# A change to a kernel

A Trainium2 kernel in Tile. Each change is traced through the code before it is run; then its result is given, and at the end why.

## The inputs

From the reference program:

~~~python
D_MODEL = 1024
BATCH = 1
SEQ = 1024
DEPTH = 1
DEC_BATCH = 8
DEC_SEQ = 1
PAST_LEN = 2048
PAGE_SIZE = 128
WINDOW = 128
ATT_BLOCK = 128
HEAD_DIM = 64
N_Q_HEADS = 8
N_KV_HEADS = 2
GQA_GROUP = N_Q_HEADS // N_KV_HEADS
ATT_WIDTH = N_Q_HEADS * HEAD_DIM
KV_WIDTH = N_KV_HEADS * HEAD_DIM
N_BUCKETS = 32
MAX_DISTANCE = WINDOW
M_HEADS = 4
M_DV = (D_MODEL // 2) // M_HEADS
M_DK = M_DV // 2
M_WIDTH = M_HEADS * M_DV
M_QK_WIDTH = M_HEADS * M_DK
MLSTM_CHUNK = 64
D_FF = -(-8 * D_MODEL // (3 * 256)) * 256
N_IN = ATT_WIDTH + 2 * KV_WIDTH + 2 * M_QK_WIDTH + 2 * M_WIDTH + 2 * M_HEADS + 2 * D_MODEL
EPS = 1e-6
NEG = -1e30
kernel_name = 'hybrid_swa_sink_mlstm_decoder_step'
_drawn_inputs = setup_inputs
def setup_inputs(seed: int = 0) -> dict:
    key = jax.random.key(seed)
    ks = jax.random.split(key, 24)
    f32 = jnp.float32
    def nrm(k, shape, scale):
        return scale * jax.random.normal(k, shape, f32)
    win_buf = min(WINDOW, PAST_LEN)
    b_if = jnp.stack([nrm(ks[9], (DEPTH, M_HEADS), 0.1),
                      jnp.linspace(3.0, 6.0, M_HEADS)[None, :] + nrm(ks[10], (DEPTH, M_HEADS), 0.1)], axis=1)
    return {
        'x_prompt': nrm(ks[0], (BATCH, SEQ, D_MODEL), 1.0),
        'x_sample': nrm(ks[1], (DEC_BATCH, DEC_SEQ, D_MODEL), 1.0),
        'cache_k_win': nrm(ks[2], (DEPTH, DEC_BATCH, win_buf, N_KV_HEADS, HEAD_DIM), 1.0),
        'cache_v_win': nrm(ks[3], (DEPTH, DEC_BATCH, win_buf, N_KV_HEADS, HEAD_DIM), 1.0),
        'state_mlstm_C': nrm(ks[4], (DEPTH, DEC_BATCH, M_HEADS, M_DV, M_DK), 0.1),
        'state_mlstm_n': nrm(ks[5], (DEPTH, DEC_BATCH, M_HEADS, M_DK), 0.1),
        'state_mlstm_m': nrm(ks[6], (DEPTH, DEC_BATCH, M_HEADS), 1.0),
        'rel_bias': nrm(ks[7], (N_BUCKETS, N_Q_HEADS), 0.1),
        'w_in': nrm(ks[8], (DEPTH, D_MODEL, N_IN), D_MODEL ** -0.5),
        'b_if': b_if,
        'sinks': nrm(ks[11], (DEPTH, N_Q_HEADS), 0.5),
        'g_attn_norm': 1.0 + nrm(ks[12], (DEPTH, D_MODEL), 0.05),
        'g_head': 1.0 + nrm(ks[13], (DEPTH, M_WIDTH), 0.05),
        'w_att_out': nrm(ks[14], (DEPTH, ATT_WIDTH, D_MODEL), ATT_WIDTH ** -0.5),
        'w_mlstm_out': nrm(ks[15], (DEPTH, M_WIDTH, D_MODEL), M_WIDTH ** -0.5),
        'w_out': nrm(ks[16], (DEPTH, D_MODEL, D_MODEL), D_MODEL ** -0.5),
        'g_ffn_norm': 1.0 + nrm(ks[17], (DEPTH, D_MODEL), 0.05),
        'w_gate': nrm(ks[18], (DEPTH, D_MODEL, D_FF), D_MODEL ** -0.5),
        'w_up': nrm(ks[19], (DEPTH, D_MODEL, D_FF), D_MODEL ** -0.5),
        'w_down': nrm(ks[20], (DEPTH, D_FF, D_MODEL), D_FF ** -0.5),
        'g_final': 1.0 + nrm(ks[21], (D_MODEL,), 0.05),
    }
def setup_inputs(seed=0):
    import zlib
    import numpy as np
    out = dict(_drawn_inputs(seed))
    spreads = {}
    factors = {'rel_bias': 7.089, 'sinks': 8.0, 'g_head': 3.493}
    for name, (base, spread) in spreads.items():
        noise = np.random.default_rng([zlib.crc32(name.encode()), seed]).standard_normal(out[name].shape)
        drawn = base * np.exp(spread * noise) if base else spread * noise
        out[name] = __import__('jax').numpy.asarray(drawn.astype(out[name].dtype))
    for name, factor in factors.items():
        out[name] = (out[name] * factor).astype(out[name].dtype)
    return out
~~~

## The kernel

This version passes the check below. Parts that the changes do not touch are left out, as marked.

~~~python
import math
from contextlib import ExitStack
import numpy as np
import concourse.bass as bass
import concourse.tile as tile
from concourse import mybir
from concourse._compat import with_exitstack
F32 = mybir.dt.float32
F32R = mybir.dt.float32r
BF16 = mybir.dt.bfloat16
AF = mybir.ActivationFunctionType
ALU = mybir.AluOpType
AX = mybir.AxisListType
PSUM = bass.MemoryType.PSUM
DRAM = bass.MemoryType.DRAM
P = 128
D = 1024
NP = 1024
NS = 8
NT = NP + NS
CW = 344
NCH = 3
CHUNKS = (0, 344), (344, 688), (688, 1032)
KD = D // P
NB = NP // P
DFF = 2816
NEG = -1e30
EPS = 1e-6
PARTS = [5, 5, 5, 5, 2]
FIRST = 4
MS = (11, 2, 6)
AS = (6, 4, 2, 1, 2, 1)
ROWS = 8
PER_M = 4.85
Z_OFF = [0, 1, 2, 2, 3, 4, 0]
LAST = (4, 5)
WARM = (17, 3, 3, 4)
START = 4
PER_A = 2.7
AHEAD = 1
LEAD = 1
A_OFF = [0, 2, 3]
EVERY = (2, 2)
ET = mybir.EngineType
IN_ORDER = (ET.PE, ET.SP, ET.Pool)
C_Q, C_K, C_V, C_MQ, C_MK, C_MV, C_O, C_I, C_GA, C_GM = (
    0, 512, 640, 768, 1024, 1280, 1792, 2304, 2312, 3336)
def _bucket(dist):
    n = np.maximum(dist, 0)
    nf = np.maximum(n, 1).astype(np.float32)
    big = 16 + (np.log(nf / np.float32(16)) / np.float32(math.log(8.0)) * np.float32(16)).astype(np.int32)
    return np.where(n < 16, n, np.minimum(big, 31))
# ... lines 53 to 69 left out
def decoder_step(ctx, tc, x_prompt, x_sample, cache_k, cache_v, st_c, st_n, st_m, rel_bias, w_in, b_if, sinks,
                 g_attn, g_head, w_att, w_ml, w_out, g_ffn, w_gate, w_up, w_down, g_final, c0, c1,
                 y_prompt, y_sample, p_kw, p_vw, p_c, p_n, p_m, s_kw, s_vw, s_c, s_n, s_m):
    nc = tc.nc
    pe, act, dve, pool, sp = nc.tensor, nc.scalar, nc.vector, nc.gpsimd, nc.sync
    kp = ctx.enter_context(tc.tile_pool(name="kp", bufs=1))
    up = ctx.enter_context(tc.tile_pool(name="up", bufs=20))
    hp = ctx.enter_context(tc.tile_pool(name="hp", bufs=4))
    tp = ctx.enter_context(tc.tile_pool(name="tp", bufs=11))
    wp = ctx.enter_context(tc.tile_pool(name="wp", bufs=2))
    mp = ctx.enter_context(tc.tile_pool(name="mp", bufs=2))
    pg = ctx.enter_context(tc.tile_pool(name="pg", bufs=3, space=PSUM))
    pa = ctx.enter_context(tc.tile_pool(name="pa", bufs=3, space=PSUM))
    pt = ctx.enter_context(tc.tile_pool(name="pt", bufs=2, space=PSUM))
    dp = ctx.enter_context(tc.tile_pool(name="dp", bufs=1, space=DRAM))
    def U(name, dt=F32, shape=None):
        return up.tile(shape or [P, NT], dt, tag="u", name=name)
    def T(name, shape, dt=F32):
        return tp.tile(shape, dt, tag="t", name=name)
    def S(name, shape, bufs=None):
        return mp.tile(shape, F32, tag="s_" + name, name=name, **({"bufs": bufs} if bufs else {}))
    def ps_g(name):
        return pg.tile([P, 512], F32, tag="g", name=name)
    def ps_a(name):
        return pa.tile([P, 512], F32, tag="a", name=name)
    def ps_t(name):
        return pt.tile([P, 512], F32, tag="t", name=name)
    def tt(eng, out, a, b, op):
        return eng.tensor_tensor(out=out, in0=a, in1=b, op=op)
    x_tok = [x_prompt[0, t * P:(t + 1) * P, :] for t in range(NB)] + [x_sample.rearrange("b s d -> (b s) d")]
    rows = [P] * NB + [NS]
    xs = []
    cst = kp.tile([P, 512], F32, name="cst")
    graw = kp.tile([12, P], F32, name="graw")
    ident, maskT, ones, grp4 = (cst[:, i * 128:(i + 1) * 128] for i in range(4))
    nhalf = kp.tile([P, 4], F32, name="nhalf")
    dve.memset(nhalf, -0.5)
    warm = kp.tile([P, 1], F32, name="warm")
    dve.memset(warm, 0.0)
    act.dma_start(cst[:, 0:P], c0[:, 0:P])
    act.activation(warm, warm, AF.Exp)
    gbc = U("gbc", shape=[P, D])
    act.dma_start(gbc, g_attn[0].partition_broadcast(P))
    wz = kp.tile([P, 512], BF16, name="wz")
    dve.memset(wz, 0.0)
    wps = ps_g("warm")
    def keep_warm(n):
        for _ in range(n):
            pe.matmul(wps, wz[:, 0:P], wz, start=True, stop=True)
    keep_warm(WARM[0])
    def x_load(t):
        xt = U(f"x{t}", shape=[P, D])
        sp.dma_start(xt[0:rows[t], :], x_tok[t])
        xs.append(xt)
    class Slice:
        def __init__(self, name, nk, srcs, width=P):
            self.name, self.nk, self.srcs, self.width = name, nk, srcs, width
        def view(self, t):
            return t[:, 0:self.nk * self.width].rearrange("p (k c) -> p k c", c=self.width)
        own = False
        def load(self):
            self.st = U("ws_" + self.name, shape=[P, 8 * P]) if self.own else wp.tile([P, 8 * P], F32, tag="ws", name="ws_" + self.name)
            for dst, src in self.srcs:
                sp.dma_start(dst(self.view(self.st)), src)
        def parts(self):
            if self.own:
                return [U(n + self.name, F32R, [P, 8 * P]) for n in ("wh_", "wl_")]
            return [wp.tile([P, 8 * P], F32R, tag=n, name=n + "_" + self.name) for n in ("wh", "wl")]
        def split(self):
            hi, lo = self.parts()
            n = self.nk * self.width
            m = 1 if n < 1024 else 2
            for i in range(m):
                ns = slice(i * n // m, (i + 1) * n // m)
                split(hi[:, ns], lo[:, ns], self.st[:, ns])
            self.w = self.view(hi), self.view(lo)
    whole = lambda t: t
    def wcols(w, r0, nk, c, name, width=P):
        return Slice(name, nk, [(whole, w[r0:r0 + nk * P, c:c + width].rearrange("(k p) c -> p k c", p=P))], width=width)
    def gemm(ps, w, rhs, cs, tick=None):
# ... lines 150 to 164 left out
    def split(hi, lo, src):
        act.activation(hi, src, AF.Copy)
        tt(dve, lo, src, hi.bitcast(F32), ALU.subtract)
    wi = w_in[0]
    def head_slice(base, name):
        return wcols(wi, 0, KD, base, name)
    def q_slice(i):
        def src(kv):
            a = C_Q + kv * 256 + i * 64
            return wi[:, a:a + 64].rearrange("(k p) c -> p k c", p=P)
        return Slice(f"q{i}", KD, [(lambda t: t[:, :, 0:64], src(0)), (lambda t: t[:, :, 64:128], src(1))])
    class GateSlice(Slice):
        def __init__(self):
            Slice.__init__(self, "if", KD, [(whole, wi[:, C_I:C_I + 8].rearrange("(k p) c -> p k c", p=P))], width=8)
        def split(self):
            big, hi = self.parts()
            pool.memset(big.bitcast(F32), 0.0)
            split(hi[:, 0:64], hi[:, 64:128], self.st[:, 0:64])
            big = big.rearrange("p (k c) -> p k c", c=P)
            for q in range(4):
                pool.tensor_copy(big[:, :, 32 * q:32 * q + 4],
                                hi[:, 64 * (q // 2):64 * (q // 2) + 64].rearrange("p (k c) -> p k c", c=8)[:, :, 4 * (q % 2):4 * (q % 2) + 4].bitcast(F32))
            self.w = (big,)
    def att_slice(j):
        def src(kv):
            return w_att[0][kv * 256:kv * 256 + 256, j * P:(j + 1) * P].rearrange("(i d) c -> d i c", d=64)
        return Slice(f"wa{j}", 4, [(lambda t: t[0:64], src(0)), (lambda t: t[64:128], src(1))])
    class Side:
        def __init__(self):
            self.gens = []
        def add(self, *g):
            self.gens.extend(g)
        def step(self, n):
            while n > 0 and self.gens:
                try:
                    next(self.gens[0])
                    n -= 1
                except StopIteration:
                    self.gens.pop(0)
        def drain(self):
            self.step(1 << 30)
# ... lines 206 to 208 left out
    def main_line(f, *a):
        n = len(nc.cur_bb.bb.instructions)
        f(*a)
        line.update(range(n, len(nc.cur_bb.bb.instructions)))
    class Tile:
        def __init__(self, prods, evac, per=0.0, before=None, pre=None):
            self.prods, self.evac, self.per, self.before, self.pre = prods, evac, per, before, pre
# ... lines 216 to 244 left out
        side.add(skewed([(t,) for t in range(3, NB + 1)], [norm_a, norm_b, norm_t, norm_c], [0, 1, 2, 3]), small_loads())
# ... lines 246 to 259 left out
            def tick():
                acc[0] += rate
                if acc[0] >= 1.0 - 1e-9:
                    acc[0] -= 1.0
                    side.step(1)
# ... lines 265 to 282 left out
    def call(f, *a):
        f(*a)
        yield
    def rstd(v):
        dve.tensor_scalar(v, v, 1.0 / D, EPS, op0=ALU.mult, op1=ALU.add)
        tt(pool, v, v, nhalf[0:v.shape[0], 0:v.shape[1]], ALU.pow)
    hhw = [hp.tile([P, 4, NT], F32R, tag="h", name=f"hh{g}") for g in range(2)]
    hlw = [hp.tile([P, 4, NT], F32R, tag="h", name=f"hl{g}") for g in range(2)]
    h = [(hhw[k // 4][:, k % 4, :], hlw[k // 4][:, k % 4, :]) for k in range(KD)]
    tiles, jobs, tail = [], [], []
    def norm_a(t):
        n = rows[t]
        ss = S("xss", [P, 1], 4)
        jk = T(f"xq{t}", [P, D], BF16)
        act.activation(jk[0:n, :], xs[t][0:n, :], AF.Square, accum_out=ss[0:n, :])
        rstd(ss[0:n, :])
        xs[t] = (xs[t], ss)
    def norm_b(t, _=None):
        n = rows[t]
        xt, ss = xs[t]
        dve.scalar_tensor_tensor(out=xt[0:n, :], in0=xt[0:n, :], scalar=ss[0:n, 0:1], in1=gbc[0:n, :], op0=ALU.mult, op1=ALU.mult)
    def norm_t(t, _=None):
        n = rows[t]
        xt = xs[t][0]
        vs = []
        for g in range(2):
            tps = (ps_t if t % 2 else ps_a)(f"xT{t}_{g}")
            v = tps.rearrange("p (k t) -> p k t", k=4)[:, :, 0:n]
            for j in range(4):
                pe.transpose(v[:, j], xt[0:n, (4 * g + j) * P:(4 * g + j + 1) * P], ident[0:n, 0:n])
            vs.append(v)
        return vs
    def norm_c(t, vs):
        ts_ = slice(t * P, t * P + rows[t])
        for g in range(2):
            split(hhw[g][:, :, ts_], hlw[g][:, :, ts_], vs[g])
    gcol = kp.tile([P, 12], F32, name="gcol")
    def gcol_job():
        gps = ps_t("gps")
        pe.transpose(gps[:, 0:12], graw, ident[0:12, 0:12])
        dve.tensor_copy(gcol, gps[:, 0:12])
        yield
    gb = kp.tile([P, 1], F32, name="gb")
# ... lines 326 to 329 left out
    def if_evac(c, ps):
        cs = slice(*CHUNKS[c])
        n = cs.stop - cs.start
        t = T(f"ifb{c}", [P, n])
        act.activation(t[0:4, :], ps[64:68, 0:n], AF.Identity, bias=gb[64:68, :])
        act.activation(t[32:36, :], ps[96:100, 0:n], AF.Identity, bias=gb[96:100, :])
        tt(dve, igr[0:4, cs], ps[0:4, 0:n], t[0:4, :], ALU.add)
        tt(dve, ra[32:36, cs], ps[32:36, 0:n], t[32:36, :], ALU.add)
# ... lines 338 to 340 left out
    def gate_rows():
# ... lines 342 to 354 left out
        dve.tensor_tensor_scan(mr[h4, 0:NP], lfr[h4, 0:NP], igr[h4, 0:NP], 0.0, op0=ALU.add, op1=ALU.max)
        sp.dma_start(p_m[0, 0, :].rearrange("(h o) -> h o", o=1), mr[h4, NP - 1:NP])
        mprev = kp.tile([4, 8], F32, name="mprev")
        dve.memset(mprev[:, 0:1], 0.0)
# ... lines 359 to 363 left out
        bme = kp.tile([4, 8], F32, name="bme")
# ... lines 365 to 373 left out
        dec = kp.tile([4, 8], F32, name="dec")
        tt(dve, dec, mprev, bme, ALU.add)
        act.activation(dec, dec, AF.Exp)
        d_bm = dp.tile([4, NP], F32, name="d_bm")
        d_dec = dp.tile([4, 8], F32, name="d_dec")
        pool.dma_start(d_bm, bm[h4, 0:NP])
        pool.dma_start(d_dec, dec)
        d_int = dp.tile([4, NP], F32, name="d_int")
        pool.dma_start(d_int, rw[64:68, 0:NP])
        decc = kp.tile([P, 2, 8], F32, name="decc")
        for j in range(2):
            for u in range(2):
                pool.dma_start(decc[64 * u:64 * u + 64, j, :], d_dec[2 * j + u:2 * j + u + 1, :].to_broadcast([64, 8]))
        yield
        cols = kp.tile([P, NB, 4, 4], F32, name="cols")
        for g in range(2):
            ps = ps_t(f"mc{g}")
            for j in range(4):
                pe.transpose(ps[:, j * P:(j + 1) * P], rw[:, (4 * g + j) * P:(4 * g + j + 1) * P], ident)
            for j in range(4):
                dve.tensor_copy(cols[:, 4 * g + j], ps[:, j * P:(j + 1) * P].rearrange("p (q r) -> p q r", r=32)[:, :, 0:4])
        ps3 = ps_t("sp3")
        pe.transpose(ps3[0:NS, 0:4], igr[0:4, NP:NT], ident[0:4, 0:4])
        pe.transpose(ps3[0:NS, 4:8], lfr[0:4, NP:NT], ident[0:4, 0:4])
        gs = kp.tile([NS, 8], F32, name="gs")
        act.copy(gs, ps3[0:NS, 0:8])
        yield d_bm, decc, cols, gs, d_int
    hm = [U(f"hm{j}") for j in range(4)]
    cst_c = [kp.tile([P, P + 1], F32, name=f"cst{j}") for j in range(2)]
    ahead = {}
    def mlstm_z(c):
        if c in ahead:
            return ahead.pop(c)
        t0 = slice(c * P, (c + 1) * P)
        bmb = T(f"bmb{c}", [P, 4, P])
        sp.dma_start(bmb, rows_out[0][:, t0].partition_broadcast(P))
        kq = T(f"kq{c}", [P, 4, P])
        if c > 0:
            iv = rows_out[4].rearrange("(j u) t -> u j t", u=2)[:, :, t0]
            for u in range(2):
                sp.dma_start(kq[64 * u:64 * u + 64, 2:4, :], iv[u].unsqueeze(0).to_broadcast([64, 2, P]))
        return bmb, kq
    def mlstm_w(c, st):
        bmb, kq = st
        t0 = slice(c * P, (c + 1) * P)
        col = rows_out[2][:, c]
        main_line(tt, dve, bmb, bmb, maskT.unsqueeze(1).to_broadcast([P, 4, P]), ALU.add)
        for hd in range(4):
            act.activation(bmb[:, hd, :], bmb[:, hd, :], AF.Exp, bias=col[:, 0, hd:hd + 1])
        if c > 0:
            for j in range(2):
                main_line(tt, dve, kq[:, 2 + j, :], kq[:, 2 + j, :], mq[j][:, t0], ALU.mult)
        return bmb, kq, col
    def mlstm_a(c, st):
        bmb, kq, col = st
        t0 = slice(c * P, (c + 1) * P)
        va = T(f"va{c}", [P, 4, P + 1])
        dve.memset(va[:, :, P:P + 1], 1.0)
        bm2 = bmb.rearrange("p (j u) t -> p u j t", u=2)
        for u in range(2):
            o = 64 * u
            sps = ps_a(f"ms{c}_{u}")
            for j in range(2):
                pe.matmul(sps[:, j * P:(j + 1) * P], mk[j][o:o + 64, t0], mq[j][o:o + 64, t0], start=True, stop=True)
            tt(dve, bm2[:, u], bm2[:, u], sps[:, 0:256].rearrange("p (j t) -> p j t", t=P), ALU.mult)
        vps = ps_t(f"mvt{c}")
        for hd in range(4):
            pe.transpose(vps[:, hd * P:(hd + 1) * P], mv[hd][:, t0], ident)
        act.copy(va[:, :, 0:P], vps.rearrange("p (h v) -> p h v", v=P))
        kps = ps_t(f"mkt{c}")
        for j in range(2):
            pe.transpose(kps[:, j * P:(j + 1) * P], mk[j][:, t0], ident)
        kw = kq[:, 0:2, :].rearrange("p a (b d) -> p (a b) d", d=64)
        tt(dve, kw, kps[:, 0:256].rearrange("p (h d) -> p h d", d=64), col[:, 1, :].unsqueeze(2).to_broadcast([P, 4, 64]), ALU.mult)
        return bmb, va, kq, kw, col
    def mlstm_b(c, st):
        bmb, va, kq, kw, col = st
        num = T(f"num{c}", [P, 2, 2, P + 1])
        for u in range(2):
            yps = ps_a(f"my{c}_{u}")
            o = slice(64 * u, 64 * u + 64)
            for j in range(2):
                v = slice(j * 129, (j + 1) * 129)
                pe.matmul(yps[:, v], bmb[:, 2 * j + u, :], va[:, 2 * j + u, :], start=True, stop=(c == 0))
                if c > 0:
                    pe.matmul(yps[:, v], kq[o, 2 + j, :], cst_c[j][o, :], start=False, stop=True)
            act.copy(num[:, :, u, :], yps[:, 0:258].rearrange("p (j v) -> p j v", v=129))
        return num.rearrange("p j u v -> p (j u) v"), va, kw, col
    def mlstm_u(c, st):
        num, va, kw, col = st
        ps = ps_a(f"mu{c}")
        for j in range(2):
            ups = ps[:, j * 129:(j + 1) * 129]
            for u in range(2):
                pe.matmul(ups[64 * u:64 * u + 64, :], kw[:, 2 * j + u, :], va[:, 2 * j + u, :], start=True, stop=True)
        for j in range(2):
            ups = ps[:, j * 129:(j + 1) * 129]
            if c == 0:
                dve.tensor_copy(cst_c[j], ups)
            else:
                dve.scalar_tensor_tensor(out=cst_c[j], in0=cst_c[j], scalar=rows_out[1][:, j, c:c + 1], in1=ups,
                                         op0=ALU.mult, op1=ALU.add)
        return num, col
    def mlstm_c(c, st):
        num, col = st
        rd = S("mrd", [P, 4])
        dve.scalar_tensor_tensor(out=rd, in0=num[:, :, P], scalar=-1.0, in1=num[:, :, P], op0=ALU.mult, op1=ALU.max)
        tt(dve, rd, rd, col[:, 3, :], ALU.max)
        dve.reciprocal(out=rd, in_=rd)
        sq = S("msq", [P, 4])
        jk = mp.tile([P, P], BF16, tag="s_jk", name=f"mj{c}")
        for hd in range(4):
            act.activation(jk, num[:, hd, 0:P], AF.Square, scale=rd[:, hd:hd + 1], accum_out=sq[:, hd:hd + 1])
        dve.tensor_scalar(sq, sq, 1.0 / P, EPS, op0=ALU.mult, op1=ALU.add)
        tt(pool, sq, sq, nhalf, ALU.pow)
        tt(dve, rd, rd, sq, ALU.mult)
        for hd in range(4):
            dve.tensor_scalar(num[:, hd, 0:P], num[:, hd, 0:P], rd[:, hd:hd + 1], None, op0=ALU.mult)
        return num
    def mlstm_d(c, num):
        t0 = slice(c * P, (c + 1) * P)
        hps = ps_t(f"mh{c}")
        for hd in range(4):
            pe.transpose(hps[:, hd * P:(hd + 1) * P], num[:, hd, 0:P], ident)
        for hd in range(4):
            act.copy(hm[hd][:, t0], hps[:, hd * P:(hd + 1) * P])
    def mlstm_state_out():
        for j in range(2):
            ps = ps_t(f"co{j}")
            pe.transpose(ps[:, 0:P], cst_c[j][:, 0:P], ident)
            o = T("co", [P, P])
            act.copy(o, ps[:, 0:P])
            sp.dma_start(p_c[0, 0, 2 * j:2 * j + 2].rearrange("h v d -> v h d"), o.rearrange("p (h d) -> p h d", d=64))
            sp.dma_start(p_n[0, 0, 2 * j:2 * j + 2].rearrange("h (d o) -> (h d) o", o=1), cst_c[j][:, P:P + 1])
    def mlstm_sample():
        sc = slice(NP, NT)
        pk = T("spk", [NS, 512])
        pk2 = T("spk2", [NS, 512])
        ps1 = ps_t("sp1")
        for j in range(2):
            pe.transpose(ps1[0:NS, j * P:(j + 1) * P], mq[j][:, sc], ident)
            pe.transpose(ps1[0:NS, 256 + j * P:256 + (j + 1) * P], mk[j][:, sc], ident)
        act.copy(pk, ps1[0:NS, :])
        ps2 = ps_t("sp2")
        for j in range(4):
            pe.transpose(ps2[0:NS, j * P:(j + 1) * P], mv[j][:, sc], ident)
        act.copy(pk2, ps2[0:NS, :])
        dq = dp.tile([NS, 4, 64], F32, name="dq")
        dk = dp.tile([NS, 4, 64], F32, name="dk")
        dv = dp.tile([NS, 512], F32, name="dv")
        dg = dp.tile([2, NS, 4], F32, name="dg")
        pool.dma_start(dq, pk[:, 0:256].rearrange("b (h d) -> b h d", d=64))
        pool.dma_start(dk, pk[:, 256:512].rearrange("b (h d) -> b h d", d=64))
        pool.dma_start(dv, pk2)
        for i in range(2):
            pool.dma_start(dg[i], rows_out[3][:, 4 * i:4 * i + 4])
        yield
        q = S("sq", [P, 64], 1)
# ... lines 532 to 546 left out
        for i in range(2):
            sp.dma_start(cs[i], cr[:, i * 1024:(i + 1) * 1024])
        for _ in range(MS[0]):
            yield
        w = S("sw", [P, 4], 1)
        main_line(tt, dve, w[:, 0:1], g[:, 2:3], g[:, 1:2], ALU.add)
        tt(dve, w[:, 1:2], w[:, 0:1], g[:, 0:1], ALU.max)
        sp.dma_start(s_m[0].rearrange("b (h o) -> (b h) o", o=1), w[:, 1:2].rearrange("(g u) o -> g u o", u=4)[:, 0, :])
        tt(dve, w[:, 0:1], w[:, 0:1], w[:, 1:2], ALU.subtract)
        tt(dve, w[:, 2:3], g[:, 0:1], w[:, 1:2], ALU.subtract)
# ... lines 557 to 559 left out
        dve.scalar_tensor_tensor(out=n0, in0=n0, scalar=w[:, 0:1], in1=k, op0=ALU.mult, op1=ALU.add)
        sp.dma_start(s_n[0].rearrange("b h d -> (b h) d"), n0.rearrange("(g u) d -> g u d", u=4)[:, 0, :])
        yield
        num = S("snum", [P, 32], 1)
        b3 = [P, 16, 64]
        for i in range(2):
# ... lines 566 to 568 left out
            dve.scalar_tensor_tensor(out=cs[i], in0=cs[i], scalar=w[:, 0:1], in1=t1, op0=ALU.mult, op1=ALU.add)
            sp.dma_start(so[:, i * 1024:(i + 1) * 1024], cs[i])
            yield
            tt(dve, t3, c3, q.unsqueeze(1).to_broadcast(b3), ALU.mult)
# ... lines 573 to 585 left out
        ps = ps_t("sps")
        pe.matmul(ps[:, 0:1], grp4, den[:, 1:2], start=True, stop=True)
        dve.tensor_scalar(den[:, 1:2], ps[:, 0:1], 1.0 / P, EPS, op0=ALU.mult, op1=ALU.add)
        tt(pool, den[:, 1:2], den[:, 1:2], nhalf[:, 0:1], ALU.pow)
        dve.tensor_scalar(num, num, den[:, 1:2], None, op0=ALU.mult)
        hr = T("shr", [NS, 512])
        dh = dp.tile([P, 32], F32, name="dh")
# ... lines 593 to 597 left out
        for j in range(4):
            pe.transpose(ps4[:, j * NS:(j + 1) * NS], hr[:, j * P:(j + 1) * P], ident[0:NS, 0:NS])
        for j in range(4):
            act.copy(hm[j][:, sc], ps4[:, j * NS:(j + 1) * NS])
    qT = [U(f"q{i}") for i in range(4)]
    kT = U("kT")
    vT = U("vT")
    biasp = [U(f"bias{kv}", shape=[P, 4, 256]) for kv in range(2)]
    sink = kp.tile([P, 8], F32, name="sink")
    nsink = kp.tile([P, 8], F32, name="nsink")
    sinks_s = kp.tile([64, 1], F32, name="sinks_s")
    bias_s = kp.tile([64, P], F32, name="bias_s")
    rb = kp.tile([33, 8], F32, name="rb")
    rows_in = []
    rep = lambda a, m: a.unsqueeze(1).to_broadcast([32, 4, m])
    samp = S("sn", [P, 64], 1), S("sg", [P, 3], 1)
    def small_loads():
        pool.dma_start(cst[:, P:], c0[:, P:])
        pool.dma_start(graw[0:8, :], g_ffn.rearrange("o (k p) -> (o k) p", p=P))
        pool.dma_start(graw[8:12, :], g_head.rearrange("o (k p) -> (o k) p", p=P))
        oh = T("oh", [33, 512])
        pool.dma_start(oh, c1)
        rows_in.append(oh)
        pool.memset(rb[32:33, :], 1.0)
        pool.dma_start(rb[0:32, :], rel_bias)
        pool.dma_start(sink, sinks[0].partition_broadcast(P))
        pool.memset(rst[0:4, :], 1.0)
        pool.memset(rst[0:4, 0:NP].rearrange("p (c t) -> p c t", t=P)[:, :, 0:1], 0.0)
        pool.memset(rw, 0.0)
        pool.dma_start(samp[0], rep(st_n[0].rearrange("b h d -> (b h) d"), 64))
        pool.dma_start(samp[1][:, 2:3], rep(st_m[0].rearrange("b (h o) -> (b h) o", o=1), 1))
        pool.dma_start(sinks_s, sinks[0].rearrange("(h o) -> h o", o=1).unsqueeze(0).to_broadcast([NS, 8, 1]))
        yield
    def bias_tables():
        oh = rows_in[0]
        rb8 = kp.tile([32, 8, 8], F32, name="rb8")
        dve.tensor_copy(rb8, rb[0:32, :].unsqueeze(1).to_broadcast([32, 8, 8]))
        dve.tensor_scalar(nsink, sink, -1.0, None, op0=ALU.mult)
        ps = ps_t("bt")
        pe.matmul(ps[0:8, 0:384], rb, oh[:, 0:384], start=True, stop=True)
        trow = T("trow", [8, 384])
        dve.tensor_copy(trow, ps[0:8, 0:384])
        d_t = dp.tile([8, 384], F32, name="d_t")
        pool.dma_start(d_t, trow)
        d_b = dp.tile([8, P, 385], F32, name="d_b")
        pool.dma_start(d_b[:, :, 0:384], d_t.unsqueeze(1).to_broadcast([8, P, 384]))
        for kv in range(2):
            b4 = d_b[4 * kv:4 * kv + 4]
            pool.dma_start(biasp[kv], bass.AP(b4.tensor, b4.offset + P - 1, [[384, P], [385 * P, 4], [1, 256]]))
        yield
        ps2 = ps_t("bts")
        pe.matmul(ps2[0:64, 0:P], rb8.rearrange("p b h -> p (b h)"), oh[0:32, 384:512], start=True, stop=True)
        dve.tensor_copy(bias_s, ps2[0:64, 0:P])
    yat = qT
    vtok = U("vtok", shape=[P, NB, P])
    ka, kl = [], []
    def k_parts():
        ka.extend(U(f"ka{kv}", F32R) for kv in range(2))
        kl.extend(U(f"kl{kv}", F32R) for kv in range(2))
        t = slice(0, NP)
        for kv in range(2):
            src = slice(64 * kv, 64 * kv + 64)
            for o in range(2):
                act.activation(ka[kv][64 * o:64 * o + 64, t], kT[src, t], AF.Copy)
            for o in range(2):
                tt(dve, kl[kv][64 * o:64 * o + 64, t], kT[src, t], ka[kv][src, t].bitcast(F32), ALU.subtract)
    def v_tokens():
        for g in range(2):
            ps = ps_t(f"vt{g}")
            for j in range(4):
                b = 4 * g + j
                pe.transpose(ps[:, j * P:(j + 1) * P], vT[:, b * P:(b + 1) * P], ident)
            act.copy(vtok[:, 4 * g:4 * g + 4, :], ps.rearrange("p (b d) -> p b d", d=P))
        sp.dma_start(p_vw[0, 0].rearrange("t k d -> t (k d)"), vtok[:, NB - 1, :])
        ps = ps_a("kt")
        pe.transpose(ps[:, 0:P], kT[:, NP - P:NP], ident)
        o = T("co", [P, P])
        act.copy(o, ps[:, 0:P])
        sp.dma_start(p_kw[0, 0].rearrange("t k d -> t (k d)"), o)
    zq = {}
    def q_parts(i, bp):
        z = T(f"az{i}_{bp}", [P, 2, 256], F32R)
        for kv in range(2):
            hs, ls = (slice(64 * o, 64 * o + 64) for o in (kv, 1 - kv))
            q = qT[i][hs, 2 * bp * P:(2 * bp + 2) * P]
            act.activation(z[hs, kv], q, AF.Copy)
            tt(dve, z[ls, kv], q, z[hs, kv].bitcast(F32), ALU.subtract)
        zq[i, bp] = z
    def attn_a(i, bp):
# ... lines 687 to 689 left out
        mx = S("amx", [P, 4], 3)
        nks = [P if 2 * bp + u == 0 else 2 * P for u in range(2)]
        spss = [ps_a(f"as{i}_{bp}_{kv}") for kv in range(2)]
        for u in range(2):
            for kv in range(2):
                b, nk = 2 * bp + u, nks[u]
                out = spss[kv][:, u * 256:u * 256 + nk]
                ks_ = slice((b + 1) * P - nk, (b + 1) * P)
                pe.matmul(out, z[:, kv, u * P:(u + 1) * P], ka[kv][:, ks_], start=True, stop=False)
                pe.matmul(out, z[:, kv, u * P:(u + 1) * P], kl[kv][:, ks_], start=False, stop=True)
        for kv in range(2):
            for u in range(2):
# ... lines 702 to 724 left out
    def attn_c(i, bp, st):
        prs, nks = st
        pTs = []
        for u in range(2):
            nkb = nks[u] // P
            tps = ps_t(f"at{i}_{bp}_{u}")
            for kv in range(2):
                for kb in range(nkb):
                    c = (2 * kv + kb) * P
                    pe.transpose(tps[:, c:c + P], prs[kv][:, u, kb * P:(kb + 1) * P], ident)
            pT = T(f"apt{i}_{bp}_{u}", [P, 512])
            cp = act.copy if u == 0 else dve.tensor_copy
            if nkb == 2:
                cp(pT, tps)
            else:
                for kv in range(2):
                    cp(pT[:, 256 * kv:256 * kv + P], tps[:, 256 * kv:256 * kv + P])
            pTs.append(pT)
        return pTs, nks
    def attn_d(i, bp, st):
        pTs, nks = st
        yps = ps_a(f"ay{i}_{bp}")
        for u in range(2):
            b, nkb = 2 * bp + u, nks[u] // P
            for kb in range(nkb):
                for kv in range(2):
                    o = 64 * kv
                    c = (2 * kv + kb) * P
                    pe.matmul(yps[o:o + 64, u * P:(u + 1) * P], vtok[:, b + 1 - nkb + kb, o:o + 64], pTs[u][:, c:c + P],
                              start=(kb == 0), stop=(kb == nkb - 1))
        act.copy(yat[i][:, 2 * bp * P:(2 * bp + 2) * P], yps[:, 0:256])
    def skewed(units, stages, offs):
        st = {}
        for t in range(len(units) + max(offs)):
            for o, f in zip(offs, stages):
                if 0 <= t - o < len(units):
                    u = units[t - o]
                    st[u] = f(*u, st[u]) if u in st else f(*u)
                    yield
    def among(main, sub, every):
        n = 0
        for _ in main:
            n += 1
            if n % every == 0:
                next(sub, None)
            yield
        yield from sub
    def attn_sample():
        sc = slice(NP, NT)
        ks = U("ks", shape=[P, NS, P])
        vs = U("vs", shape=[P, NS, P])
        sp.dma_start(ks[1:P, :, :], cache_k[0, :, 1:P].rearrange("b j k d -> j b (k d)"))
        sp.dma_start(vs[1:P, :, :], cache_v[0, :, 1:P].rearrange("b j k d -> j b (k d)"))
        ps = ps_t("snew")
        pe.transpose(ps[0:NS, 0:P], kT[:, sc], ident)
        pe.transpose(ps[0:NS, P:2 * P], vT[:, sc], ident)
        new = T("snewt", [NS, 2 * P])
        act.copy(new, ps[0:NS, 0:2 * P])
        pool.dma_start(ks[0:1, :, :], new[:, 0:P])
        pool.dma_start(vs[0:1, :, :], new[:, P:2 * P])
# ... lines 785 to 790 left out
        for g in range(2):
            ps = ps_t(f"kst{g}")
            for j in range(4):
                pe.transpose(ps[:, j * P:(j + 1) * P], ks[:, 4 * g + j, :], ident)
            act.copy(kst[:, 4 * g:4 * g + 4, :], ps.rearrange("p (b d) -> p b d", d=P))
        for _ in range(AS[1]):
            yield
# ... lines 798 to 804 left out
        ps = ps_t("ssT")
        for b in range(NS):
            pe.matmul(ps[:, 8 * b:8 * b + 8], kst[:, b, :], qb[:, b, :], start=True, stop=True)
        sT = S("sT", [P, 64], 1)
        act.copy(sT, ps[:, 0:64])
        for _ in range(AS[3]):
            yield
        ps = ps_t("ss")
        pe.transpose(ps[0:64, 0:P], sT, ident)
        pr = S("spr", [64, P], 1)
        c = S("sc4", [64, 4], 1)
# ... lines 816 to 827 left out
        ps = ps_t("spt")
        pe.transpose(ps[:, 0:64], pr, ident[0:64, 0:64])
        pT = S("spT", [P, 64], 1)
        act.copy(pT, ps[:, 0:64])
        for _ in range(AS[5]):
            yield
        ps = ps_t("spv")
        for b in range(NS):
            pe.matmul(ps[:, 8 * b:8 * b + 8], vs[:, b, :], pT[:, 8 * b:8 * b + 8], start=True, stop=True)
        pv = ps[:, 0:64].rearrange("p (b h) -> p h b", h=8)
        for i in range(4):
            dve.tensor_copy(yat[i][0:64, sc], pv[0:64, i, :])
            dve.tensor_copy(yat[i][64:128, sc], pv[64:128, 4 + i, :])
    def w1(base, name):
        return wcols(wi, 0, KD, base, name)
    def plain(sl, dst, scale, per, before=None):
        def evac(c, ps):
            a, b = CHUNKS[c]
            act.activation(dst[:, a:b], ps[:, 0:b - a], AF.Copy, scale=scale)
        tiles.append(Tile([(sl, h)], evac, per, before))
    rows_out = []
    def rows_job():
        g = gate_rows()
        next(g)
        for _ in range(ROWS):
            yield
        main_line(lambda: rows_out.extend(next(g)))
        for c in range(AHEAD):
            ahead[c] = mlstm_z(c)
        yield
# ... lines 858 to 864 left out
    def mlstm_start():
        main = skewed([(c,) for c in range(NB)], [mlstm_z, mlstm_a, mlstm_b, mlstm_u, mlstm_c, mlstm_d, mlstm_w], Z_OFF)
        side.add(among(main, mlstm_sample(), EVERY[0]), call(mlstm_state_out), call(k_parts), *[call(q_parts, 0, n) for n in range(LEAD)])
    def attn_start():
        side.drain()
        v_tokens()
        main = skewed([(i, bp) for i in range(4) for bp in range(4)], [attn_a, attn_c, attn_d], A_OFF)
        side.add(among(main, attn_sample(), EVERY[1]))
    plain(w1(C_K, "k"), kT, 1.0, PER_M, mlstm_start)
    plain(w1(C_V, "v"), vT, 1.0, PER_M)
    for i in range(4):
        plain(q_slice(i), qT[i], 0.125, PER_M if i < 2 else PER_A, attn_start if i == 2 else None)
    zo = [None] * 4
    def head_gate(j, cs):
        dve.scalar_tensor_tensor(out=hm[j][:, cs], in0=hm[j][:, cs], scalar=gcol[:, 8 + j:9 + j], in1=zo[j][:, cs], op0=ALU.mult, op1=ALU.mult)
    def o_tile(j):
        def before():
            zo[j] = U(f"zo{j}")
        def evac(c, ps):
            cs = slice(c * CW, (c + 1) * CW)
            z = zo[j][:, cs]
            if c == 0:
                act.activation(z, ps[:, 0:CW], AF.Exp, scale=-1.0)
                dve.tensor_scalar(z, z, 1.0, None, op0=ALU.add)
                dve.reciprocal(out=z, in_=z)
                head_gate(j, cs)
            else:
                act.copy(z, ps[:, 0:CW])
        return Tile([(w1(C_O + j * P, f"o{j}"), h)], evac, PER_A, before)
    tiles.extend(o_tile(j) for j in range(4))
    ym, ya, mixm, mixed = [], [], [None] * KD, []
    def pair_split(dst, src, gate=False):
        def pre(c):
            if c == 0:
                dst.extend((U(f"{src[0].name[:2]}h{j}", F32R), U(f"{src[0].name[:2]}l{j}", F32R)) for j in range(4))
            cs = slice(c * CW, (c + 1) * CW)
            for j in range(4):
                if gate and c:
                    main_line(lambda: act.activation(zo[j][:, cs], zo[j][:, cs], AF.Sigmoid))
                    head_gate(j, cs)
                split(dst[j][0][:, cs], dst[j][1][:, cs], src[j][:, cs])
        return pre
    def gm_tile(j):
        def before():
            mixm[j] = U(f"mixm{j}")
            if j == 0:
                side.drain()
        def evac(c, ps, ps2):
            cs = slice(c * CW, (c + 1) * CW)
            sg = S("sg1", [P, CW], 2)
            act.activation(sg, ps[:, 0:CW], AF.Sigmoid)
            tt(dve, mixm[j][:, cs], ps2[:, 0:CW], sg, ALU.mult)
        return Tile([(w1(C_GM + j * P, f"gm{j}"), h), (wcols(w_ml[0], 0, 4, j * P, f"wm{j}"), ym)], evac, 0, before, pair_split(ym, hm, True) if j == 0 else None)
    tiles.extend(gm_tile(j) for j in range(KD))
    def mix_split(j, c):
        cs = slice(c * CW, (c + 1) * CW)
        split(mixed[j][0][:, cs], mixed[j][1][:, cs], mixm[j][:, cs])
    def ga_tile(j):
        def before():
            if j == KD - 1:
                xr_load(0)
                xr_load(1)
        def evac(c, ps, ps2):
            cs = slice(c * CW, (c + 1) * CW)
            sg = S("sg1", [P, CW], 2)
            act.activation(sg, ps[:, 0:CW], AF.Sigmoid)
            tt(dve, sg, ps2[:, 0:CW], sg, ALU.mult)
            tt(dve, mixm[j][:, cs], mixm[j][:, cs], sg, ALU.add)
        return Tile([(w1(C_GA + j * P, f"ga{j}"), h), (att_slice(j), ya)], evac, 0, before, pair_split(ya, yat) if j == 0 else None)
    tiles.extend(ga_tile(j) for j in range(KD))
    x1 = [None] * KD
    xr = {}
    def xr_load(q):
        cols_ = slice(q * 256, (q + 1) * 256)
        for i in range(0, NB, 2):
            t = T(f"xr{i}_{q}", [P, 2, 256])
            sp.dma_start(t, x_prompt[0, i * P:(i + 2) * P, cols_].rearrange("(u p) d -> p u d", p=P))
            xr[q, i], xr[q, i + 1] = t[:, 0], t[:, 1]
        t = T(f"xr{NB}_{q}", [P, 256])
        sp.dma_start(t[0:NS, :], x_tok[NB][:, cols_])
        xr[q, NB] = t
    def residual():
        n_ = 0
        for k in range(KD):
            x1[k] = U(f"x1_{k}")
            q, o = k // 2, k % 2 * P
            for grp in ([0, 1, 2], [3, 4, 5], [6, 7, 8]):
# ... lines 952 to 955 left out
                for j, t in enumerate(grp):
                    n = rows[t]
                    pe.transpose(tps[:, j * P:j * P + n], xr[q, t][0:n, o:o + P], ident[0:n, 0:n])
                act.copy(x1[k][:, a:a + wid], tps[:, 0:wid])
                if k in (1, 3) and grp[0] == 6:
                    xr_load(q + 2)
# ... lines 962 to 965 left out
    def ffn_split(j, c):
        cs = slice(c * CW, (c + 1) * CW)
        g = gcol[:, j:j + 1]
        act.activation(f[j][0][:, cs], x1[j][:, cs], AF.Copy, scale=g)
        dve.scalar_tensor_tensor(out=f[j][1][:, cs], in0=x1[j][:, cs], scalar=g, in1=f[j][0][:, cs].bitcast(F32),
                                 op0=ALU.mult, op1=ALU.subtract)
    def wo_start():
        g = [[hp.tile([P, 4, NT], F32R, tag="h", name=f"m{n}{i}") for i in range(2)] for n in "hl"]
        mixed.extend((g[0][k // 4][:, k % 4, :], g[1][k // 4][:, k % 4, :]) for k in range(KD))
        side.add(residual())
    def wo_tile(j):
        def before():
            if j == 0:
                wo_start()
                ssq[0] = U("ssq")
        def evac(c, ps):
            cs = slice(c * CW, (c + 1) * CW)
            tt(dve, x1[j][:, cs], ps[:, 0:CW], x1[j][:, cs], ALU.add)
            if j == 0:
                act.activation(ssq[0][:, cs], x1[j][:, cs], AF.Square)
            else:
                sg = S("sg1", [P, CW], 2)
                act.activation(sg, x1[j][:, cs], AF.Square)
                tt(dve, ssq[0][:, cs], ssq[0][:, cs], sg, ALU.add)
        def pre(c):
            for k in range(KD):
                mix_split(k, c)
            if c == 0:
                side.step(2)
        return Tile([(wcols(w_out[0], 0, KD, j * P, f"wo{j}"), mixed)], evac, 1, before, pre if j == 0 else None)
    tiles.extend(wo_tile(j) for j in range(KD))
    def ffn_start():
        side.drain()
        g = [[hp.tile([P, 4, NT], F32R, tag="h", name=f"f{n}{i}") for i in range(2)] for n in "hl"]
        f.extend((g[0][k // 4][:, k % 4, :], g[1][k // 4][:, k % 4, :]) for k in range(KD))
# ... lines 1001 to 1005 left out
        ps = ps_t(f"rs{c}")
# ... lines 1007 to 1024 left out
        def before():
            if m == 0:
                ffn_start()
                side.add(*[rr_job(c) for c in range(NCH)])
            ac.append((U(f"ah{m}", F32R), U(f"al{m}", F32R)))
        def pre(c):
            for j in range(KD):
                ffn_split(j, c)
        def evac(c, ps, ps2):
            ah, al = ac[-1]
            cs = slice(c * CW, (c + 1) * CW)
            z = S("sg1", [P, CW], 2)
            tt(dve, z, ps[:, 0:CW], rr[0][:, cs], ALU.mult)
            act.activation(z, z, AF.Silu)
            u = S("sg2", [P, CW], 2)
            tt(dve, u, ps2[:, 0:CW], rr[0][:, cs], ALU.mult)
            tt(dve, u, u, z, ALU.mult)
            split(ah[:, cs], al[:, cs], u)
        return Tile([(wcols(w_gate[0], 0, KD, m * P, f"wg{m}"), f), (wcols(w_up[0], 0, KD, m * P, f"wu{m}"), f)], evac, 3 if m == 0 else 1, before, pre if m == 0 else None)
    def down_tile(m0, nm, j, ac):
        def evac(c, ps):
            cs = slice(c * CW, (c + 1) * CW)
            tt(dve, x1[j][:, cs], ps[:, 0:CW], x1[j][:, cs], ALU.add)
        return Tile([(wcols(w_down[0], m0 * P, nm, j * P, f"wd{m0}_{j}"), ac)], evac)
# ... lines 1049 to 1051 left out
        tiles.extend(up_tile(m, ac) for m in range(m0, m0 + nm))
# ... lines 1053 to 1065 left out
    def fin_half(t, g):
        n = rows[t]
        if g == 0:
            fin[t] = U(f"yo{t}", shape=[P, D]), S("fss", [P, 3], 3), [], len(fin)
        ot, ss, pss, pos = fin[t]
        ps = (ps_a, ps_t)[pos % 2](f"yt{t}_{g}")
        for j in range(4):
            k = 4 * g + j
            pe.transpose(ps[0:n, j * P:(j + 1) * P], x1[k][:, t * P:t * P + n], ident)
        act.activation(ot[0:n, g * 512:(g + 1) * 512], ps[0:n, :], AF.Square, accum_out=ss[0:n, g:g + 1])
        pss.append(ps)
    def fin_stat(t):
        n = rows[t]
        ss = fin[t][1]
        tt(dve, ss[0:n, 2:3], ss[0:n, 0:1], ss[0:n, 1:2], ALU.add)
        rstd(ss[0:n, 2:3])
    def fin_out(t):
        n = rows[t]
        ot, ss, pss, pos = fin[t]
        dve.scalar_tensor_tensor(out=ot[0:n, 0:512], in0=pss[0][0:n, :], scalar=ss[0:n, 2:3], in1=gf[0:n, 0:512],
                                 op0=ALU.mult, op1=ALU.mult)
        act.activation(ot[0:n, 512:D], pss[1][0:n, :], AF.Copy, scale=ss[0:n, 2:3])
        tt(pool, ot[0:n, 512:D], ot[0:n, 512:D], gf[0:n, 512:D], ALU.mult)
        sp.dma_start(y_tok[t], ot[0:n, :])
    def fin_gain(t, g):
        n = rows[t]
        ot, ss, pss, pos = fin[t]
        gs = slice(g * 512, (g + 1) * 512)
        tt(dve, ot[0:n, gs], pss[g][0:n, :], gf[0:n, gs], ALU.mult)
    def fin_last(t):
        n = rows[t]
        ot, ss, pss, pos = fin[t]
        dst = y_tok[t].rearrange("t (g d) -> g t d", g=2)
        dve.tensor_scalar(ot[0:n, 0:512], ot[0:n, 0:512], ss[0:n, 2:3], None, op0=ALU.mult)
        act.activation(ot[0:n, 512:D], ot[0:n, 512:D], AF.Copy, scale=ss[0:n, 2:3])
        sp.dma_start(dst[0], ot[0:n, 0:512])
        act.dma_start(dst[1], ot[0:n, 512:D])
    late = []
    def fin_late():
        if late:
            fin_out(late.pop())
    def finish(toks):
        for t in toks:
            fin_half(t, 0)
            yield
            fin_half(t, 1)
            fin_stat(t)
            fin_late()
            late.append(t)
            yield
    def fl_job(j, a, wid):
        cs = slice(a, a + wid)
        hi, lo = tail[j // 4].w
        js = slice((j % 4) * P, (j % 4 + 1) * P)
        ps = ps_g(f"fl{j}_{a}")
        gemm(ps, (hi[:, :, js], lo[:, :, js]), ac, cs)
        tt(dve, x1[j][:, cs], ps[:, 0:wid], x1[j][:, cs], ALU.add)
# ... lines 1123 to 1136 left out
    def last_rows(t, u):
        fin_gain(t, 0)
        fin_half(t, 1)
        fin_half(u, 1)
        fin_gain(t, 1)
        fin_stat(t)
        fin_gain(u, 0)
        fin_stat(u)
        fin_last(t)
        fin_gain(u, 1)
        fin_last(u)
# ... lines 1148 to 1150 left out
    for n, i in enumerate(nc.cur_bb.bb.instructions):
        if i.engine in IN_ORDER or n < mark[0] or n in line:
            if i.engine in order:
                tc.add_manual_dep(i, order[i.engine].name, mybir.DependencyInfo(mybir.DependencyClass.NoSync, mybir.DependencyReason.DATA),
                                  reason="program order")
            order[i.engine] = i
_INS = ['x_prompt', 'x_sample', 'cache_k_win', 'cache_v_win', 'state_mlstm_C', 'state_mlstm_n', 'state_mlstm_m',
        'rel_bias', 'w_in', 'b_if', 'sinks', 'g_attn_norm', 'g_head', 'w_att_out', 'w_mlstm_out', 'w_out',
        'g_ffn_norm', 'w_gate', 'w_up', 'w_down', 'g_final', 'c0', 'c1']
_OUTS = [((1, 1024, 1024), 'float32'), ((8, 1, 1024), 'float32'),
# ... lines 1161 to 1164 left out
def kernel(**inputs):
# ... lines 1166 to 1174 left out
    for name in _INS:
        a = _np.ascontiguousarray(inputs[name])
        arrays[f"in_{name}_dram"] = a
        args.append(nc.dram_tensor(f"in_{name}_dram", a.shape, _mybir.dt.from_np(a.dtype), kind="ExternalInput").ap())
    for i, (shape, dtype) in enumerate(_OUTS):
        dt = _mybir.dt.from_np(_np.dtype(dtype))
        args.append(nc.dram_tensor(f"out_{i}_dram", shape, dt, kind="ExternalOutput").ap())
# ... lines 1182 to 1186 left out
~~~

## The check

Each version is built for the chip and then run in the instruction-level simulator with its race detector on. The run must end, and the outputs must be finite and agree with the reference within bounds. A version can fail by a data race, a semaphore race, a deadlock, NaN or inf, wrong values, a read of memory that it has not written, or a refusal by the build. The simulator fills memory that was never written with NaN and refuses most reads of bytes that still belong to an earlier tile. Tile gives a tile its slot at its first write; tiles of one tag take their slots in the order in which the code first writes them, while other ready work may be reordered; a deadlock over slots is found when the kernel is built. The race detector takes semaphore waits and drains, with what follows from them, as order. Queue order serves between TensorE's matmuls and transposes, except in the row-tile case below; on another engine it does not order a compute instruction's write after an earlier compute instruction's read, whatever the distance. It also counts as data races, when nothing orders them, two engines on one PSUM bank and 32-partition quadrant, reads included; two matmuls from different row tiles of one tiling mode into one bank and quadrant; and two Pool instructions in which different Q7 cores both read or both write the same 16 partitions, the cores being counted from each operand's start partition. A wait on an engine's compute instruction covers its earlier compute instructions. Most reads of SBUF or PSUM bytes last written under another tensor's name are refused, padding included.

## Change 1, to the kernel above

~~~diff
--- before.py
+++ after.py
@@ -110,7 +110,7 @@
     act.activation(warm, warm, AF.Exp)
     gbc = U("gbc", shape=[P, D])
     act.dma_start(gbc, g_attn[0].partition_broadcast(P))
-    wz = kp.tile([P, 512], BF16, name="wz")
+    wz = T("wz", [P, 512], BF16)
     dve.memset(wz, 0.0)
     wps = ps_g("warm")
     def keep_warm(n):
@@ -399,7 +399,8 @@
         act.copy(gs, ps3[0:NS, 0:8])
         yield d_bm, decc, cols, gs, d_int
     hm = [U(f"hm{j}") for j in range(4)]
-    cst_c = [kp.tile([P, P + 1], F32, name=f"cst{j}") for j in range(2)]
+    cst_c = [[kp.tile([P, P + 1], F32, name=f"cst{j}{u}") for u in range(2)] for j in range(2)]
+    half = [slice(64 * u, 64 * u + 64) for u in range(2)]
     ahead = {}
     def mlstm_z(c):
         if c in ahead:
@@ -451,12 +452,11 @@
         num = T(f"num{c}", [P, 2, 2, P + 1])
         for u in range(2):
             yps = ps_a(f"my{c}_{u}")
-            o = slice(64 * u, 64 * u + 64)
             for j in range(2):
                 v = slice(j * 129, (j + 1) * 129)
                 pe.matmul(yps[:, v], bmb[:, 2 * j + u, :], va[:, 2 * j + u, :], start=True, stop=(c == 0))
                 if c > 0:
-                    pe.matmul(yps[:, v], kq[o, 2 + j, :], cst_c[j][o, :], start=False, stop=True)
+                    pe.matmul(yps[:, v], kq[:, 2 + j, :], cst_c[j][u], start=False, stop=True)
             act.copy(num[:, :, u, :], yps[:, 0:258].rearrange("p (j v) -> p j v", v=129))
         return num.rearrange("p j u v -> p (j u) v"), va, kw, col
     def mlstm_u(c, st):
@@ -467,12 +467,13 @@
             for u in range(2):
                 pe.matmul(ups[64 * u:64 * u + 64, :], kw[:, 2 * j + u, :], va[:, 2 * j + u, :], start=True, stop=True)
         for j in range(2):
-            ups = ps[:, j * 129:(j + 1) * 129]
-            if c == 0:
-                dve.tensor_copy(cst_c[j], ups)
-            else:
-                dve.scalar_tensor_tensor(out=cst_c[j], in0=cst_c[j], scalar=rows_out[1][:, j, c:c + 1], in1=ups,
-                                         op0=ALU.mult, op1=ALU.add)
+            for u in range(2):
+                cu, ups = cst_c[j][u][half[u], :], ps[half[u], j * 129:(j + 1) * 129]
+                if c == 0:
+                    dve.tensor_copy(cu, ups)
+                else:
+                    dve.scalar_tensor_tensor(out=cu, in0=cu, scalar=rows_out[1][half[u], j, c:c + 1], in1=ups,
+                                             op0=ALU.mult, op1=ALU.add)
         return num, col
     def mlstm_c(c, st):
         num, col = st
@@ -500,11 +501,13 @@
     def mlstm_state_out():
         for j in range(2):
             ps = ps_t(f"co{j}")
-            pe.transpose(ps[:, 0:P], cst_c[j][:, 0:P], ident)
+            for u in range(2):
+                pe.transpose(ps[:, half[u]], cst_c[j][u][half[u], 0:P], ident[half[u], half[u]])
             o = T("co", [P, P])
             act.copy(o, ps[:, 0:P])
             sp.dma_start(p_c[0, 0, 2 * j:2 * j + 2].rearrange("h v d -> v h d"), o.rearrange("p (h d) -> p h d", d=64))
-            sp.dma_start(p_n[0, 0, 2 * j:2 * j + 2].rearrange("h (d o) -> (h d) o", o=1), cst_c[j][:, P:P + 1])
+            for u in range(2):
+                sp.dma_start(p_n[0, 0, 2 * j + u].rearrange("(d o) -> d o", o=1), cst_c[j][u][half[u], P:P + 1])
     def mlstm_sample():
         sc = slice(NP, NT)
         pk = T("spk", [NS, 512])
@@ -624,6 +627,9 @@
         pool.memset(rst[0:4, :], 1.0)
         pool.memset(rst[0:4, 0:NP].rearrange("p (c t) -> p c t", t=P)[:, :, 0:1], 0.0)
         pool.memset(rw, 0.0)
+        for j in range(2):
+            for u in range(2):
+                pool.memset(cst_c[j][u][half[1 - u], :], 0.0)
         pool.dma_start(samp[0], rep(st_n[0].rearrange("b h d -> (b h) d"), 64))
         pool.dma_start(samp[1][:, 2:3], rep(st_m[0].rearrange("b (h o) -> (b h) o", o=1), 1))
         pool.dma_start(sinks_s, sinks[0].rearrange("(h o) -> h o", o=1).unsqueeze(0).to_broadcast([NS, 8, 1]))
~~~

### Trace

1. The hunks in order.
- H1: `wz` moves from `kp` to the pool `tp`, tag "t" (11 slots), [128, 512] bf16, 1024 B per partition.
- H2: `cst_c` becomes four `kp` tiles `cst{j}{u}`, [128, 129] fp32; `half[0]` = 0:64, `half[1]` = 64:128.
- H3: in `mlstm_b` the state matmul reads `kq[:, 2 + j, :]` and `cst_c[j][u]` over 128 partitions instead of 64; it writes `yps`, tag "a".
- H4: in `mlstm_u` four DVE updates of 64 partitions replace two of 128; PSUM `mu{c}`, scalar `decc`.
- H5: in `mlstm_state_out` two transposes of 64 partitions per j go into one tile `co{j}`, tag "t" of `pt`, columns 0:64 and 64:128; `p_n` is written by two DMAs per j.
- H6: `small_loads` gains four Pool memsets of `cst_c[j][u][half[1 - u], :]`.

2. H1. Does `wz` hold a "t" slot long enough to deadlock? `dve.memset(wz, 0.0)` is the first write of that tag and takes one slot of 11. Its readers are the matmuls of `keep_warm`: `keep_warm(WARM[0])` = 17 at once; WARM[1..3] = 3, 3, 4 are presumably used in `run`, which is partly left out. Until then 10 slots remain for `xq{t}` and `oh`. Each `xq{t}` has one access, the Square in `norm_a`, and frees its slot right after. The printed lines show no cycle. The memset covers all 1024 B before the first matmul, so no stale read.

3. Space. `kp` loses 1024 B (`wz`) and gains 2 × 516 = 1032 B before padding, about 1088 B if each tile pads to 544. The "t" slot is already larger (`num` is 2·2·129·4 = 2064 B, `va` 2064 B), so it does not grow. Net growth is under 100 B. The total cannot be formed, since lines are left out.

4. H6. Who writes each byte of `cst{j}{u}`? For u = 0 the memset covers partitions 64:128, for u = 1 partitions 0:64, all 129 columns. At c = 0, `dve.tensor_copy(cu, ups)` writes `half[u]`. Both halves are then written under the tile's own name before the first full read at c = 1. Pool neighbours: `pool.memset(rw, 0.0)` before, a DMA after. The memsets go to four different tiles, so no two of them write the same bytes with different Q7 cores; they read nothing.

5. H3, reads. Trip c = 0: only `bmb × va` with `start=True, stop=True`; no state read. Trip c = 1, u = 0, j = 0: `kq[:, 2, :]` is filled in `mlstm_z` by the loop over u, `kq[64 * u:64 * u + 64, 2:4, :]`, so all 128 partitions are written for c > 0, and `mlstm_w` multiplies all 128 by `mq[j][:, t0]`. With Z_OFF = [0, 1, 2, 2, 3, 4, 0], `mlstm_b(c)` and `mlstm_u(c)` run at tick c + 2, b first, so b(1) at tick 3 follows u(0) at tick 2, and b(7) reads the state left by u(6). Tile tracks these tile dependencies.

6. H3, values. out = kqᵀ·cst over 128 rows. For u = 0, rows 64:128 of `cst` are zero and `kq` is finite there, so the sum equals the old 64-row product; likewise for u = 1. Accumulation flags are unchanged: j = 0 start, add; j = 1 start at columns 129:258 clears the bank's bits after the j = 0 group is finished, then adds. All matmuls into `yps` are now full 128-row, a single row tile, so this bank is safe.

7. H4. `ps[half[u], j * 129:(j + 1) * 129]` is written by the matmul into `ups[64 * u:64 * u + 64, :]`, which is unchanged. For u = 1: `in0` = `cu` starts at partition 64, the pointer scalar `rows_out[1][half[u], j, c:c + 1]` starts at 64, `in1` is PSUM at 64. The SBUF inputs start on the same partition and only one tensor input is PSUM, so the operands are legal. `decc[64 * u:64 * u + 64, j, :]` holds head 2j + u, which matches; c runs 1..7 within 8 columns. All four readers of the bank are DVE, after the four matmuls. Values equal the old ones.

8. H5, DMAs. `p_n[0, 0, 2 * j + u]` is 64 elements; the source `cst_c[j][u][half[u], P:P + 1]` is 64 partitions × 1. Heads 0..3 are each written once. Shapes agree.

9. H5, transposes, shapes. j = 0, u = 0: input `cst00[0:64, 0:128]`, identity `ident[0:64, 0:64]`, output `ps[:, 0:64]`, 128 partitions × 64 columns. u = 1: input `cst01[64:128, 0:128]`, identity `ident[64:128, 64:128]`, output `ps[:, 64:128]`. The diagonal block is a valid 64 × 64 identity, and together the two fill columns 0:128 that `act.copy(o, ps[:, 0:P])` reads. The values would be right.

10. H5, row tiles. Do the two transposes come from different row tiles into one bank and quadrant? The Trainium skill, "TensorE: Matmul & The Clock Gate", states that a transpose is a matmul and that the row position of a tile follows the start partition of the SBUF operands. The first has K = 64 starting at partition 0: row tile 0. The second has K = 64 starting at 64: row tile 64. Both have 64 rows and 128 output partitions, so the tiling mode is the same. Both write the one tile `ps = ps_t(f"co{j}")`, one 2 KiB bank, bytes 0:256 and 256:512, on all four quadrants.

11. Is anything ordering them? They are adjacent on the PE queue, in the loop `for u in range(2)`. The loop at the end of the kernel adds only `DependencyClass.NoSync` edges, which is queue order, and queue order does not serve across row tiles. Could the second transpose's input wait supply order? It waits on the DVE update of `cst01` at c = 7, which depends on the `mu7` matmuls; those precede the first transpose on PE, so that wait does not cover it. The Trainium skill, "PSUM — Partial Sum Buffer", states that different row tiles must not reach the same bank at once, that software has to synchronise them, and that disjoint columns do not help. The old code issued one 128-row transpose per bank. Elsewhere `mlstm_a` gives each 64-row tile its own bank, `ps_a(f"ms{c}_{u}")`; H5 does not. The conflict stands for j = 0 and again for j = 1.

12. Weighing. H2, H3, H4 and H6 close on printed lines. H1 leaves a small chance of a slot deadlock and step 3 a small chance of a space refusal, both at build time and neither shown by a printed line. The pair of transposes into `co0` in `mlstm_state_out` is unordered on every schedule: row tiles 0 and 64, one bank, the same quadrants. The forecast is that the build succeeds and the race detector reports a PSUM bank conflict there.

Verdict before the run: it fails with a data race (chance of passing: 10 in 100).

### Result

The version failed with a data race.

~~~text
PsumBankConflict: PSUM bank conflict (core 0): PE WRITE(co0_2302) and the earlier PE WRITE(co0_2302) both use PSUM bank 6, partitions 0-31, and nothing orders them: the earlier instruction is PE instruction #1263 and engine PE is only synchronized with PE instructions through #1246. PSUM collision: two Tensor Engine matmuls from different row tiles (stationary operands at SBUF partitions 0 and 64, tiling mode 64x128) write the same PSUM bank quadrant (partitions 0-127 and 0-127) without ordering. The PE array runs different row tiles of one tiling mode concurrently; on trn2 this is NRT error 1004 (PSUM_COLLISION) at 4 or more fp32 columns per matmul and silently wrong sums at 1-2 columns.
Prior Instruction I-2303 :  PE Matmult wait:S[Activation_49]>=233 out=[dt.float32@co0_2302_set:[[512, 128], [1, 64]]] in=[dt.float32@cst_84_set:[[512, 64], [1, 64]], dt.float32@cst00_140_set:[[129, 64], [1, 128]]] start_tensor_calc=True stop_tensor_calc=True is_transpose=True tile_size=(64, 128) tile_position=(0, 0) 
Current Instruction I-2304 :  PE Matmult out=[dt.float32@co0_2302_set+64:[[512, 128], [1, 64]]] in=[dt.float32@cst_84_set+32832:[[512, 64], [1, 64]], dt.float32@cst01_141_set+8256:[[129, 64], [1, 128]]] start_tensor_calc=True stop_tensor_calc=True is_transpose=True tile_size=(64, 128) tile_position=(64, 0)  update:S[PE_49]+=8
~~~

## Trying a fix

Steps 10 and 11 already found this fault: PE instructions I-2303 and I-2304 are the two half transposes into co0, at tile positions (0, 0) and (64, 0). A repair must keep both in one row tile; the zeroed halves of cst00 and cst01 permit full 128-row transposes.

~~~diff
--- before.py
+++ after.py
@@ -503,7 +503,8 @@
             ps = ps_t(f"co{j}")
             for u in range(2):
-                pe.transpose(ps[:, half[u]], cst_c[j][u][half[u], 0:P], ident[half[u], half[u]])
+                pe.transpose(ps[:, u * P:(u + 1) * P], cst_c[j][u][:, 0:P], ident)
             o = T("co", [P, P])
-            act.copy(o, ps[:, 0:P])
+            for u in range(2):
+                act.copy(o[:, half[u]], ps[:, 192 * u:192 * u + 64])
             sp.dma_start(p_c[0, 0, 2 * j:2 * j + 2].rearrange("h v d -> v h d"), o.rearrange("p (h d) -> p h d", d=64))
             for u in range(2):
~~~

Both transposes now use 128 rows, so queue order serves. They fill columns 0:256 of one bank; the copies take 0:64 and 192:256, the live halves, and fill all of o. No tile or slot is added. The remaining risk is a fault hidden by the first one, such as the Pool memsets that start at partition 64 beside those that start at 0, where different Q7 cores write the same partitions. The run got past them, so that weighs little. Chance of passing: 86 in 100.

The patched version passed the check.

The patched version passed, which confirms that, apart from the same conflict for j = 1, nothing the check tests was hidden behind the conflict in `co0`. It was not run on a chip. The patch cures the fault and keeps every hunk's aim, but writes twice as many PSUM columns per j. "A repair must keep both in one row tile" is too strong: a PSUM bank for each u, as in `ps_a(f"ms{c}_{u}")`, also separates row tiles. The try's remark on the Pool memsets is too wide: the four memsets of `cst_c` all run on Q7 cores 0 to 3, counted from the start partition, and those that start at 0 cover only 0:64, so none of them shares partitions with one that starts at 64 on other cores.

## Why change 1 failed

The rule comes from the message and from the Trainium skill, "PSUM — Partial Sum Buffer": different row tiles may not reach one bank and quadrant at once, and software must order them. The two agree. Before the change, a single 128-row transpose per bank protected these lines. A chip would be harmed too: at 64 fp32 columns per transpose, above the threshold of 4, overlap raises error 1004 (not run).

The trace in hindsight. One detail of step 11 is not borne out: it says that the second transpose waits on the DVE update of `cst01`, but the message prints that instruction with no wait at all. Its conclusion, that no such wait orders the pair, stands. Step 4 clears the Pool memsets because they write different tiles, while the check's rule goes by partitions and Q7 cores; the run reported nothing there, but that reason does not show why. A pair to examine is `pool.memset(rw, 0.0)`, where cores 4 to 7 write partitions 64:128, and the memset of `cst00` after it, where cores 0 to 3 write them; the printed lines do not show what orders that pair.

Steps 10 and 11 decided it, and the message confirms their conclusion. The build succeeded, which settles the slot deadlock doubt of step 2 and the space doubt of step 3. The patched version keeps the lines that steps 4 to 8 examine unchanged and passes with them, which supports their conclusions in the simulator, though no run tested one of them alone. The failing run stopped at `co0`, so the conflict that step 11 also finds for j = 1 was never reported.

To carry over. When a change splits one 128-partition matmul or PE transpose into pieces whose SBUF operands start at different partitions, check whether the pieces write the same PSUM bank and quadrant. Queue order on TensorE and disjoint columns do not separate different row tiles of one tiling mode; a semaphore wait between them, or a bank for each row tile, does.
